# A change to a kernel

A Trainium2 kernel in Tile. Each change is traced through the code before it is run; then its result is given, and at the end why.

## The inputs

From the reference program:

~~~python
D_MODEL = 1024
BATCH = 1
SEQ = 256
DEPTH = 1
MEM_LEN = 256
NSA_HEADS = 8
NSA_GROUPS = 2
NSA_HPG = NSA_HEADS // NSA_GROUPS
NSA_DH = D_MODEL // 16
NSA_WIDTH = NSA_HEADS * NSA_DH
KV_WIDTH = NSA_GROUPS * NSA_DH
CMP_LEN = 32
CMP_STRIDE = 16
SEL_BLOCK = 64
SEL_TOP = 16
WINDOW = 512
NSA_QBLOCK = 64
CONV_WIDTH = D_MODEL // 2
CONV_K = 31
GLA_HEADS = 4
GLA_DK = D_MODEL // 16
GLA_DV = D_MODEL // 8
GLA_RANK = 16
GLA_TAU = 16.0
GLA_CHUNK = 64
REL_BUCKETS = 32
REL_MAX_DIST = 128
XA_HEADS = 4
XA_DH = D_MODEL // XA_HEADS
N_EXPERTS = 32
TOP_K = 4
D_EXPERT = D_MODEL
SWIGLU_ALPHA = 1.702
SWIGLU_LIMIT = 7.0
MOE_BLOCK = 128
N_BRANCH = 3
BRANCH_WIDTH = D_MODEL // 2
DEEPNORM_ALPHA = (2 * DEPTH) ** 0.25
DEEPNORM_BETA = (8 * DEPTH) ** -0.25
IN_SIZES = (NSA_WIDTH, 6 * KV_WIDTH, 3 * NSA_HEADS, 2 * CONV_WIDTH,
            GLA_HEADS * GLA_DK, GLA_HEADS * GLA_DK, GLA_HEADS * GLA_DV, GLA_RANK,
            GLA_HEADS * GLA_DV, N_BRANCH * D_MODEL)
~~~

The reference program's inputs, by name, type and shape:

~~~text
x: float32 [1, 256, 1024]
mem: float32 [1, 256, 1024]
rel_bias: float32 [32, 8]
w_in: float32 [1, 1024, 6952]
cmp_pe: float32 [1, 2, 32, 64]
cmp_w1: float32 [1, 2, 32, 64, 64]
cmp_b1: float32 [1, 2, 64]
cmp_w2: float32 [1, 2, 64, 64]
conv_w: float32 [1, 31, 512]
conv_b: float32 [1, 512]
conv_norm_g: float32 [1, 512]
conv_norm_b: float32 [1, 512]
gla_gate_w: float32 [1, 16, 256]
gla_gate_b: float32 [1, 256]
gla_norm_g: float32 [1, 128]
w_branch: float32 [1, 3, 512, 1024]
w_out: float32 [1, 1024, 1024]
xa_wq: float32 [1, 1024, 1024]
xa_wkv: float32 [1, 1024, 2048]
xa_wo: float32 [1, 1024, 1024]
router_w: float32 [1, 1024, 32]
router_b: float32 [1, 32]
expert_w_gu: float32 [1, 32, 1024, 2048]
expert_b_gu: float32 [1, 32, 2048]
expert_w_down: float32 [1, 32, 1024, 1024]
expert_b_down: float32 [1, 32, 1024]
norm_g: float32 [1, 3, 1024]
norm_b: float32 [1, 3, 1024]
~~~

## The kernel

This version passes the check below. Parts that the changes do not touch are left out, as marked.

~~~python
import math
from contextlib import ExitStack
import numpy as np
import concourse.bass as bass
import concourse.tile as tile
from concourse import mybir
import concourse._compat as _compat
def _warn_once_fixed(msg, *args, **kwargs):
    kwargs.pop("level", None)
_compat.warn_once_per_call_stack = _warn_once_fixed
_compat.log.warn_once_per_call_stack = _warn_once_fixed
try:
    bass.log.warn_once_per_call_stack = _warn_once_fixed
except Exception:
    pass
F32 = mybir.dt.float32
F32R = mybir.dt.float32r
I32 = mybir.dt.int32
U32 = mybir.dt.uint32
AF = mybir.ActivationFunctionType
ALU = mybir.AluOpType
AX = mybir.AxisListType
ENG = mybir.EngineType
PSUM = bass.MemoryType.PSUM
DRAM = bass.MemoryType.DRAM
P = 128
S = 256
D = 1024
E = 32
CAP = 64
ALPHA = 2.0 ** 0.25
NEG = -1.0e30
TAPS = 31
NCMP = 15
R0 = 6
RM = 12
class Front:
    def __init__(self, tc, I, dbg):
        self.tc, self.nc, self.I, self.dbg = tc, tc.nc, I, dbg
    def dump(self, name, ap):
        if self.dbg and name in self.dbg:
            self.nc.sync.dma_start(self.dbg[name], ap)
    def copy(self, out, in_, scale=1.0):
        self.nc.scalar.activation(out, in_, AF.Copy, scale=scale)
    def split(self, h, l, src):
        self.copy(h, src)
        self.nc.vector.tensor_sub(l, src, h.bitcast(F32))
    def transpose(self, out, in_):
        k = in_.shape[0]
        self.nc.tensor.transpose(out, in_, self.ident[0:k, 0:k])
    def bank(self):
        return self.ps_s.tile([P, 512], F32, name="s")
    def wslot(self, w, r0, c0, n, pair=False):
        t = self.ring.tile([P, 4, 512], F32, name="w")
        self.nc.sync.dma_start(t[:, :, :n], w[r0:r0 + 512, c0:c0 + n].rearrange("(j p) c -> p j c", p=P))
        h = self.wsp.tile([P, 4, 512], F32R, name="wh")
        l = self.wsp.tile([P, 4, 512], F32R, name="wl")
        if pair:
            for j in range(4):
                hv, lv = (a[:, j, :].rearrange("p (i g d) -> p i g d", i=4, g=2) for a in (h, l))
                self.split(hv, lv, t[:, j, :].rearrange("p (g i d) -> p i g d", g=2, i=4))
        else:
            self.split(h[:, :, :n], l[:, :, :n], t[:, :, :n])
        return h, l
    def project(self, w, c0, n, outs, x, nslots=2, pair=False):
        nc = self.nc
        xh, xl = x
        nb = 1 + max(o[0] for o in outs)
        banks = []
        for b in range(nb):
            bk = self.ps_b.tile([P, 512], F32, name="big")
            banks.append(bk)
        seen = set()
        for s in range(nslots):
            wh, wl = self.wslot(w, s * 512, c0, n, pair)
            for j in range(4):
                kt = s * 4 + j
                last = kt == nslots * 4 - 1
                for o in outs:
                    b, off = o[0], o[1]
                    if o[2] == 'T':
                        ops = ((o[3](wh, j), xh[:, kt, :]), (o[3](wh, j), xl[:, kt, :]), (o[3](wl, j), xh[:, kt, :]))
                        dst = banks[b][:, off:off + S]
                    else:
                        t = o[4]
                        ts = slice(t * P, t * P + P)
                        a, z = o[3]
                        ops = ((xh[:, kt, ts], wh[:, j, a:z]), (xh[:, kt, ts], wl[:, j, a:z]), (xl[:, kt, ts], wh[:, j, a:z]))
                        dst = banks[b][:, off:off + z - a]
                    for i, (l, r) in enumerate(ops):
                        nc.tensor.matmul(dst, l, r, start=(b not in seen), stop=(last and i == 2), skip_group_check=True)
                        seen.add(b)
        return banks
    @staticmethod
    def col(a):
        return lambda w, j: w[:, j, a:a + P]
    def projT(self, w, c0, x, nslots=2, pair=False):
        return self.project(w, c0, 512, [(m // 2, (m % 2) * S, 'T', self.col(m * P)) for m in range(4)], x, nslots, pair)
    def projN(self, w, c0, x, nslots=2):
        return self.project(w, c0, 512, [(t, 0, 'N', (0, 512), t) for t in range(2)], x, nslots)
    def to_T(self, pool, nat, nk, name, nbufs=None):
        h = pool.tile([P, nk, S], F32R, name=name + "h", bufs=nbufs)
        l = pool.tile([P, nk, S], F32R, name=name + "l", bufs=nbufs)
        for k2 in range(nk // 2):
            b = self.bank()
            for k in range(2):
                for t in range(2):
                    self.transpose(b[:, k * S + t * P:k * S + t * P + P],
                                   nat[:, t, (k2 * 2 + k) * P:(k2 * 2 + k) * P + P])
            v = b[:].rearrange("p (k t) -> p k t", k=2)
            self.split(h[:, 2 * k2:2 * k2 + 2, :], l[:, 2 * k2:2 * k2 + 2, :], v)
        return h, l
    def bcast_rows(self, dst, src):
        n = src.shape[-1]
        self.nc.scalar.dma_start(dst, bass.AP(tensor=src.tensor, offset=src.offset, ap=[[0, P], [1, n]]))
    def consts(self, cst):
        nc, I = self.nc, self.I
        self.ident = cst.tile([P, P], F32, name="ident")
        self.ones = cst.tile([P, P], F32, name="ones")
        nc.vector.memset(self.ones[:], 1.0)
        nc.gpsimd.affine_select(out=self.ident[:], in_=self.ones[:], pattern=[[-1, P]], compare_op=ALU.is_equal,
                                fill=0.0, base=0, channel_multiplier=1)
        self.nhalf = cst.tile([P, 8], F32, name="nhalf")
        nc.vector.memset(self.nhalf[:], -0.5)
    def rpow(self, pool, out, in_, eps, n):
        v = pool.tile([P, 8], F32, name="rp")
        self.nc.vector.tensor_scalar_add(v[:, :n], in_, eps)
        self.nc.gpsimd.tensor_tensor(out=out, in0=v[:, :n], in1=self.nhalf[:, :n], op=ALU.pow)
    def norm(self, pool, r, out, gb):
        nc = self.nc
        st = pool.tile([P, 2, 6], F32, name="st")
        for c in range(2):
            nc.vector.bn_stats(st[:, c, :], r[:, c * 512:c * 512 + 512])
        mv = pool.tile([P, 2], F32, name="mv")
        nc.vector.bn_aggr(mv[:], st[:])
        rs = pool.tile([P, 1], F32, name="rs")
        self.rpow(pool, rs[:], mv[:, 1:2], 1e-5, 1)
        nc.vector.tensor_scalar(out, r, mv[:, 0:1], rs[:, 0:1], op0=ALU.subtract, op1=ALU.mult)
        nc.vector.tensor_mul(out, out, gb[:, 0, :])
        nc.vector.tensor_add(out, out, gb[:, 1, :])
    def rel_table(self, pool):
        nc, I = self.nc, self.I
        rel = pool.tile([33, 8], F32, name="rel")
        nc.vector.memset(rel[:], NEG)
        nc.scalar.dma_start(rel[0:32, :], I['rel_bias'])
        oh = pool.tile([33, 512], F32, name="oh")
        nc.scalar.dma_start(oh[:], I['onehot'])
        q = pool.tile([P, 8, 512], F32, name="relq")
        for h in range(8):
            b = self.bank()
            nc.tensor.matmul(b[:], rel[:, h:h + 1].to_broadcast([33, P]), oh[:], start=True, stop=True)
            if h % 2:
                nc.vector.tensor_copy(q[:, h, :], b[:])
            else:
                self.copy(q[:, h, :], b[:])
        skew = self.dram.tile([P, 8, 512], F32, name="skew")
        nc.scalar.dma_start(skew[:], q[:])
        return skew
    def rel_wide(self, wide, skew):
        d = skew[:]
        self.nc.scalar.dma_start(wide[:], bass.AP(tensor=d.tensor, offset=d.offset + 127,
                                                  ap=[[8 * 512 - 1, P], [512, 8], [1, 384]]))
    def conv_in(self, pool):
        nc, I = self.nc, self.I
        w = I['w_in']
        rows = pool.tile([34, 512], F32, name="crow")
# ... lines 167 to 170 left out
        self.cp = cp = pool.tile([P, 4, 34], F32, name="cp")
# ... lines 172 to 175 left out
        u = pool.tile([P, 4, 30 + S], F32, name="cu")
        nc.vector.memset(u[:, :, 0:30], 0.0)
        sg = pool.tile([P, 4, S], F32, name="csg")
# ... lines 179 to 186 left out
    def conv_out(self, pool, opool):
        nc = self.nc
        u, cp = self.cu, self.cp
        y = pool.tile([P, 4, S], F32, name="cy")
# ... lines 191 to 195 left out
        omean = pool.tile([P, P], F32, name="omean")
# ... lines 197 to 201 left out
        sq = pool.tile([P, 4, S], F32, name="csg")
# ... lines 203 to 207 left out
        rs = pool.tile([P, 2], F32, name="crs")
# ... lines 209 to 215 left out
        sg = pool.tile([P, 4, S], F32, name="csg")
        nc.scalar.activation(sg[:], y[:], AF.Sigmoid)
        nc.vector.tensor_mul(y[:], y[:], sg[:])
        h = opool.tile([P, 4, S], F32R, name="boh")
        l = opool.tile([P, 4, S], F32R, name="bol")
        self.split(h[:], l[:], y[:])
        self.dump('conv', y[:])
        return h, l
    def gla_in(self, keep, pool):
        nc, I = self.nc, self.I
        w = I['w_in']
        self.gq = pool.tile([P, 2, S], F32, name="gq")
        self.gk = pool.tile([P, 2, S], F32, name="gk")
# ... lines 229 to 231 left out
        self.gv = pool.tile([P, 2, 512], F32, name="gv")
# ... lines 233 to 235 left out
        gg = pool.tile([P, P], F32, name="gg")
        self.bcast_rows(gg[:], I['gla_norm_g'])
        self.sgr = pool.tile([P, 2, 512], F32, name="sgr")
# ... lines 239 to 244 left out
    def misc_in(self, keep, pool):
        nc, I = self.nc, self.I
        w = I['w_in']
        mw = pool.tile([P, 8, 40], F32, name="mw")
        nc.scalar.dma_start(mw[:, :, 0:16], w[:, 3352:3368].rearrange("(j p) c -> p j c", p=P))
        nc.scalar.dma_start(mw[:, :, 16:40], w[:, 1280:1304].rearrange("(j p) c -> p j c", p=P))
        mh = pool.tile([P, 8, 40], F32R, name="mh")
        ml = pool.tile([P, 8, 40], F32R, name="ml")
# ... lines 253 to 262 left out
        ga = pool.tile([P, 2, 16], F32, name="ga")
        nc.vector.tensor_copy(ga[:], v[:, :, 0:16])
        self.ng = keep.tile([P, 2, 8, 3], F32, name="ng")
# ... lines 266 to 269 left out
        gaT = pool.tile([16, S], F32, name="gaT")
        nc.vector.tensor_copy(gaT[:], b[0:16, 0:S])
        gw = pool.tile([16, S], F32, name="gw")
# ... lines 273 to 276 left out
        z = pool.tile([P, 2, S], F32, name="gz")
        for m in range(2):
            nc.vector.tensor_scalar_add(z[:, m, :], b[:, m * S:m * S + S], self.rowc[:, m:m + 1])
        az = pool.tile([P, 2, S], F32, name="ge")
# ... lines 281 to 284 left out
        self.gB = pool.tile([P, 2, 2, P], F32, name="gB")
# ... lines 286 to 289 left out
    def gla(self, pool, opool):
        nc, I = self.nc, self.I
        lm = pool.tile([P, 6, P], I32, name="lm")
        nc.scalar.dma_start(lm[:], I['levels'])
        at = pool.tile([P, 2, 4, P], F32, name="gat")
        ax = pool.tile([P, 2, 2, P], F32, name="gax")
        nc.vector.memset(at[:], 0.0)
        B = self.gB[:].rearrange("p m t s -> p (m t s)")
        q = self.gq[:].rearrange("p m t -> p (m t)")
        k = self.gk[:].rearrange("p m t -> p (m t)")
        for lev in range(-1, 8):
            if lev < 0:
                L = R = None
            else:
# ... lines 304 to 306 left out
                dd = pool.tile([P, 512], F32, name="gd", bufs=2)
                xx = pool.tile([P, 512], F32, name="gx", bufs=3)
# ... lines 309 to 353 left out
        oc = pool.tile([P, 2, 512], F32, name="goc")
        for t in range(2):
# ... lines 356 to 362 left out
            ss = pool.tile([P, 4], F32, name="gss")
            junk = pool.tile([P, P], F32, name="junk")
# ... lines 365 to 367 left out
            rs = pool.tile([P, 4], F32, name="grs")
# ... lines 369 to 373 left out
        self.dump('gla', oc[:])
        return self.to_T(opool, oc, 4, "bo")
    def nsa_in(self, pool):
        nc, I = self.nc, self.I
        w = I['w_in']
        self.nq = pool.tile([P, 4, S], F32, name="nq")
# ... lines 380 to 382 left out
        pe = pool.tile([16, 2, P], F32, name="pe")
        for kv in range(2):
            nc.scalar.dma_start(pe[:, kv, :], I['cmp_pe'][kv].rearrange("(a b) d -> a (b d)", b=2))
        b = self.bank()
        for kv in range(2):
            self.transpose(b[:, kv * 16:kv * 16 + 16], pe[:, kv, :])
        peT = pool.tile([P, 2, 16], F32, name="peT")
        nc.vector.tensor_copy(peT[:], b[:, 0:32].rearrange("p (a l) -> p a l", a=2))
        b = self.project(w, 512, 512, [(0, 0, 'T', self.col(0)), (0, S, 'T', self.col(P)), (1, 0, 'T', self.col(2 * P)),
                                       (1, S, 'N', (384, 512), 0), (1, S + P, 'N', (384, 512), 1)], self.x)
        self.nk = pool.tile([P, 2, S], F32, name="nk")
        self.nv = pool.tile([P, 2, 2, P], F32, name="nv")
        blk = pool.tile([P, 2, 16, 2, NCMP], F32, name="blk")
        for kv in range(2):
            for g in range(2):
                for lp in range(2):
                    src = b[0][g * 64:g * 64 + 64, kv * S + lp:kv * S + lp + 1]
                    src = bass.AP(tensor=src.tensor, offset=src.offset, ap=[src.ap[0], [2, 16], [16, NCMP]])
                    rr = slice(lp * 64, lp * 64 + 64)
                    nc.vector.tensor_add(blk[rr, kv, :, g, :], src, peT[rr, kv, :, None].to_broadcast([64, 16, NCMP]))
        self.copy(self.nk[:, 0, :], b[1][:, 0:S])
        self.copy(self.nv[:, 0], b[1][:, S:].rearrange("p (t c) -> p t c", t=2))
# ... lines 405 to 407 left out
        w1 = self.ring.tile([P, 2, 16, 64], F32, name="w")
        for kv in range(2):
            nc.sync.dma_start(w1[:, kv], I['cmp_w1'][kv].rearrange("(a b) d e -> (b d) a e", b=2))
        w2 = pool.tile([P, 64], F32, name="cw2")
        nc.scalar.dma_start(w2[:], I['cmp_w2'].rearrange("k d e -> (k d) e"))
        b = self.bank()
        for kv in range(2):
            for a in range(16):
                nc.tensor.matmul(b[kv * 64:kv * 64 + 64, 0:30], w1[:, kv, a, :], blk[:, kv, a].rearrange("p g c -> p (g c)"),
                                 start=(a == 0), stop=(a == 15), skip_group_check=True)
        y = pool.tile([P, 30], F32, name="cmy")
        nc.vector.tensor_scalar_add(y[:], b[:, 0:30], self.rowc[:, 2:3])
        t2 = pool.tile([P, 30], F32, name="cmt")
# ... lines 421 to 433 left out
        self.kc = pool.tile([P, NCMP], F32, name="kc")
        nc.vector.tensor_copy(self.kc[:], b[:, 0:NCMP])
        self.vc = pool.tile([NCMP, P], F32, name="vc")
        nc.vector.tensor_copy(self.vc[:], b2[0:NCMP, 0:P])
    def nsa(self, pool, opool, wide):
        nc = self.nc
        oa = pool.tile([P, 2, 512], F32, name="noa")
        for t in range(2):
            ts = slice(t * P, t * P + P)
            for br in range(3):
                acc = self.bank()
                sums = pool.tile([P, 8], F32, name="nsum")
                for g in range(2):
# ... lines 447 to 451 left out
                    s = pool.tile([P, 4, 16] if br == 0 else [P, 4, S], F32, name="nsc" if br == 0 else "ns", bufs=3)
# ... lines 453 to 462 left out
                    mx = pool.tile([P, 4], F32, name="nmx")
# ... lines 464 to 470 left out
                    for j in range(1 if br == 0 else t + 1):
# ... lines 472 to 475 left out
                        pt = pool.tile([P, 4, P], F32, name="npt", bufs=3)
# ... lines 477 to 486 left out
                cf = pool.tile([P, 8], F32, name="ncf")
# ... lines 488 to 496 left out
                else:
                    tmp = pool.tile([P, 8, 64], F32, name="ntmp")
                    nc.vector.tensor_mul(tmp[:], av, cb)
                    nc.vector.tensor_add(ov, ov, tmp[:])
        self.dump('nsa', oa[:])
        return self.to_T(opool, oa, 4, "bo")
    def merge(self, pool, merged, br, o, first, last, mh, ml):
        nc, I = self.nc, self.I
        for half in range(2):
            g = pool.tile([P, 4, S], F32, name="mg")
# ... lines 507 to 510 left out
            for i in range(2):
# ... lines 512 to 516 left out
                else:
                    nc.vector.tensor_mul(gi, gi, v)
                    nc.vector.tensor_add(merged[:, ms, :], merged[:, ms, :], gi)
                if last:
                    self.split(mh[:, ms, :], ml[:, ms, :], merged[:, ms, :])
    def out_norm(self, pool, w, o, res, out, gb):
# ... lines 523 to 525 left out
        for c in range(4):
            bk = self.ps_b.tile([P, 512], F32, name="big")
# ... lines 528 to 543 left out
    def mem_kv(self, pool, kT, v):
        nc, I = self.nc, self.I
        mem = self.ring.tile([P, 2, D], F32, name="w")
# ... lines 547 to 556 left out
    def xattn(self, pool, x1, kT, v):
        nc, I = self.nc, self.I
        x1T = self.to_T(pool, x1, 8, "xo")
        q = pool.tile([P, 8, S], F32, name="xq")
# ... lines 561 to 564 left out
        pt = pool.tile([P, 4, 2, S], F32, name="xpt")
        for t in range(2):
            ts = slice(t * P, t * P + P)
            p = pool.tile([P, 4, S], F32, name="xp", bufs=2)
            mx = pool.tile([P, 4], F32, name="xmx", bufs=2)
            sm = pool.tile([P, 4], F32, name="xsm", bufs=2)
# ... lines 571 to 584 left out
            for h in range(4):
                nc.vector.tensor_scalar_mul(p[:, h, :], p[:, h, :], sm[:, h:h + 1])
            for mt in range(2):
                b = self.bank()
                for h in range(4):
                    self.transpose(b[:, h * P:h * P + P], p[:, h, mt * P:mt * P + P])
                src = b[:].rearrange("p (h q) -> p h q", h=4)
                if mt:
                    self.copy(pt[:, :, mt, ts], src)
                else:
                    nc.vector.tensor_copy(pt[:, :, mt, ts], src)
        oh = pool.tile([P, 8, S], F32R, name="xoh")
        ol = pool.tile([P, 8, S], F32R, name="xol")
        for h in range(4):
            b = self.bank()
            for dt in range(2):
                for mt in range(2):
                    nc.tensor.matmul(b[:, dt * S:dt * S + S], v[:, mt, h * S + dt * P:h * S + dt * P + P], pt[:, h, mt, :],
                                     start=(mt == 0), stop=(mt == 1))
            self.split(oh[:, 2 * h:2 * h + 2, :], ol[:, 2 * h:2 * h + 2, :], b[:].rearrange("p (k t) -> p k t", k=2))
        return oh, ol
class Moe:
    def __init__(self, f, ring_of):
        self.f, self.nc, self.tc, self.I = f, f.nc, f.tc, f.I
        self.ring_of = ring_of
    def route(self, cst, wk, x2):
        nc, I, f = self.nc, self.I, self.f
        rw = wk.tile([P, 8, E], F32, name="rw", bufs=1)
        nc.scalar.dma_start(rw[:], I['router_w'].rearrange("(j p) e -> p j e", p=P))
        rb = wk.tile([P, E], F32, name="rb", bufs=1)
        f.bcast_rows(rb[:], I['router_b'])
        ioe = cst.tile([P, E], F32, name="ioe")
        nc.gpsimd.iota(ioe[:], pattern=[[1, E]], base=0, channel_multiplier=0, allow_small_or_imprecise_dtypes=True)
        tri = wk.tile([P, P], F32, name="tri", bufs=1)
        nc.gpsimd.affine_select(out=tri[:], in_=f.ones[:], pattern=[[1, P]], compare_op=ALU.is_gt, fill=0.0, base=0,
                                channel_multiplier=-1)
        xT = wk.tile([P, 8, S], F32, name="x2T", bufs=1)
        for k2 in range(4):
            b = f.bank()
            for k in range(2):
                for t in range(2):
                    f.transpose(b[:, k * S + t * P:k * S + t * P + P], x2[:, t, (k2 * 2 + k) * P:(k2 * 2 + k) * P + P])
            src = b[:].rearrange("p (k t) -> p k t", k=2)
            if k2 % 2:
                nc.vector.tensor_copy(xT[:, 2 * k2:2 * k2 + 2, :], src)
            else:
                f.copy(xT[:, 2 * k2:2 * k2 + 2, :], src)
        self.G = G = cst.tile([P, 2, E], F32, name="G")
        M = wk.tile([P, 2, E], F32, name="M", bufs=1)
        for t in range(2):
            b = f.bank()
            for kt in range(8):
                nc.tensor.matmul(b[:, 0:E], xT[:, kt, t * P:t * P + P], rw[:, kt, :], start=(kt == 0), stop=(kt == 7))
            lg = wk.tile([P, E], F32, name="lg")
            nc.vector.tensor_add(lg[:], b[:, 0:E], rb[:])
            m8 = wk.tile([P, 8], F32, name="m8")
            nc.vector.max(m8[:], lg[:])
            i8 = wk.tile([P, 8], U32, name="i8")
            nc.vector.max_index(i8[:], m8[:], lg[:])
            fi = wk.tile([P, 4], F32, name="fi")
            nc.vector.tensor_copy(fi[:], i8[:, 0:4])
            nm = wk.tile([P, 1], F32, name="nm")
            nc.vector.tensor_scalar_mul(nm[:], m8[:, 0:1], -1.0)
            ex = wk.tile([P, 4], F32, name="ex")
            sm = wk.tile([P, 1], F32, name="sm")
            nc.scalar.activation(ex[:], m8[:, 0:4], AF.Exp, bias=nm[:, 0:1], accum_out=sm[:])
            nc.vector.reciprocal(sm[:], sm[:])
            nc.vector.tensor_scalar_mul(ex[:], ex[:], sm[:, 0:1])
            for k in range(4):
                if k == 0:
                    nc.vector.tensor_scalar(G[:, t, :], ioe[:], fi[:, 0:1], ex[:, 0:1], op0=ALU.is_equal, op1=ALU.mult)
                    nc.vector.tensor_scalar(M[:, t, :], ioe[:], fi[:, 0:1], None, op0=ALU.is_equal)
                else:
                    tg = wk.tile([P, E], F32, name="tg")
                    nc.vector.tensor_scalar(tg[:], ioe[:], fi[:, k:k + 1], ex[:, k:k + 1], op0=ALU.is_equal, op1=ALU.mult)
                    nc.vector.tensor_add(G[:, t, :], G[:, t, :], tg[:])
                    nc.vector.scalar_tensor_tensor(M[:, t, :], ioe[:], fi[:, k:k + 1], M[:, t, :], op0=ALU.is_equal, op1=ALU.add)
        self.posm = posm = cst.tile([P, 2, E], F32, name="posm")
        b = f.bank()
        nc.tensor.matmul(b[:, 0:E], tri[:], M[:, 0, :], start=True, stop=True)
        nc.tensor.matmul(b[:, E:2 * E], tri[:], M[:, 1, :], start=True, stop=False)
        nc.tensor.matmul(b[:, E:2 * E], f.ones[:], M[:, 0, :], start=False, stop=True)
        nc.tensor.matmul(b[0:1, 2 * E:3 * E], f.ones[:, 0:1], M[:, 0, :], start=True, stop=False)
        nc.tensor.matmul(b[0:1, 2 * E:3 * E], f.ones[:, 0:1], M[:, 1, :], start=False, stop=True)
        nc.vector.tensor_scalar_add(posm[:], b[:, 0:2 * E].rearrange("p (t e) -> p t e", t=2), 1.0)
        nc.vector.tensor_mul(posm[:], posm[:], M[:])
        nc.vector.tensor_scalar_add(posm[:], posm[:], -1.0)
        self.cnt = cst.tile([1, E], I32, name="cnt")
        nc.vector.tensor_copy(self.cnt[:], b[0:1, 2 * E:3 * E])
    def load(self, e):
        W = []
        for k in range(8):
            w = self.ring_of()
            self.nc.sync.dma_start(w[:].rearrange("p a b -> p (a b)"), self.I['expert_w_gu'][e, k * P:k * P + P, :])
            W.append(w[:].rearrange("p a b -> p (a b)"))
        for k in range(4):
            w = self.ring_of()
            self.nc.sync.dma_start(w[:].rearrange("p a b -> p (a b)").rearrange("p (j d) -> p j d", j=2),
                                   self.I['expert_w_down'][e, k * 2 * P:(k + 1) * 2 * P, :].rearrange("(j p) d -> p j d", p=P))
            W.append(w[:].rearrange("p a b -> p (a b)"))
        return W
    def setup(self, cst, wk, pm, y, x2h, x2l):
        nc, I, f = self.nc, self.I, self.f
        self.y, self.wk, self.pm, self.x2h, self.x2l = y, wk, pm, x2h, x2l
        self.io = cst.tile([P, CAP], F32, name="io")
        nc.gpsimd.iota(self.io[:], pattern=[[1, CAP]], base=0, channel_multiplier=0, allow_small_or_imprecise_dtypes=True)
        self.bg = cst.tile([P, 2 * D], F32, name="bg")
        nc.gpsimd.memset(self.bg[:], 0.0)
        nc.scalar.dma_start(self.bg[0:E, :], I['expert_b_gu'])
        bd = wk.tile([P, D], F32, name="bd", bufs=1)
        nc.gpsimd.memset(bd[:], 0.0)
        nc.scalar.dma_start(bd[0:E, :], I['expert_b_down'])
        GT = wk.tile([P, 2, P], F32, name="GT", bufs=1)
        nc.gpsimd.memset(GT[:], 0.0)
        b = pm.tile([P, 512], F32, name="m")
        for t in range(2):
            f.transpose(b[0:E, t * P:t * P + P], self.G[:, t, :])
        nc.vector.tensor_copy(GT[0:E], b[0:E, 0:S].rearrange("p (t q) -> p t q", t=2))
        for t in range(2):
            for c in range(2):
                nc.tensor.matmul(y[:, t, c, :], GT[:, t, :], bd[:, c * 512:c * 512 + 512], start=True, stop=False,
                                 skip_group_check=True)
    def block(self, e, blk, W, last):
        nc, f, wk, pm, y = self.nc, self.f, self.wk, self.pm, self.y
        pe = wk.tile([P, 2, CAP], F32R, name="pe")
        for t in range(2):
            nc.vector.tensor_scalar(pe[:, t, :], self.io[:], float(CAP * blk), self.posm[:, t, e:e + 1], op0=ALU.add,
                                    op1=ALU.is_equal)
        pf = pe[:].bitcast(F32)
        pg = wk.tile([P, 2, 2, CAP], F32, name="pg")
        for t in range(2):
            nc.vector.tensor_scalar_mul(pg[:, t], pf[:, t, None, :].to_broadcast([P, 2, CAP]), self.G[:, t, e:e + 1])
        b = pm.tile([P, 512], F32, name="m")
        for t in range(2):
            f.transpose(b[:, t * P:t * P + P], pg[:, t].rearrange("p a s -> p (a s)"))
        pgT = wk.tile([P, 2, P], F32, name="pgT")
        f.copy(pgT[:], b[:, 0:S].rearrange("p (t q) -> p t q", t=2))
        b = pm.tile([P, 512], F32, name="m")
        for d in range(8):
            ds_ = slice(d * P, d * P + P)
            for i, (x, t) in enumerate(((self.x2h, 0), (self.x2l, 0), (self.x2h, 1), (self.x2l, 1))):
                nc.tensor.matmul(b[:, d * CAP:d * CAP + CAP], x[:, t, ds_], pe[:, t, :], start=(i == 0), stop=(i == 3))
        xT = wk.tile([P, 8, CAP], F32, name="xT")
        nc.vector.tensor_copy(xT[:], b[:].rearrange("p (d s) -> p d s", d=8))
        gu = self.pgu.tile([P, 2, 512], F32, name="gu")
        for k in range(9):
            for c in range(4):
                h, j = c % 2, c // 2
                cs = slice(c * 512, c * 512 + 512)
                if k == 0:
                    l, r = f.ident[:, e:e + 1].to_broadcast([P, CAP]), self.bg[:, cs]
                else:
                    l, r = xT[:, k - 1, :], W[k - 1][:, cs]
                nc.tensor.matmul(gu[64 * h:64 * h + 64, j, :], l, r, start=(k == 0), stop=(k == 8), skip_group_check=True)
        gc = wk.tile([P, 512], F32, name="gc")
        nc.vector.tensor_scalar_min(gc[:], gu[:, 0, :], 7.0)
        sg = wk.tile([P, 512], F32, name="sg")
        nc.scalar.activation(sg[:], gc[:], AF.Sigmoid, scale=1.702)
        uc = wk.tile([P, 512], F32, name="uc")
        nc.vector.tensor_scalar(uc[:], gu[:, 1, :], 7.0, -7.0, op0=ALU.min, op1=ALU.max)
        nc.vector.tensor_mul(gc[:], gc[:], sg[:])
        nc.vector.scalar_tensor_tensor(uc[:], uc[:], 1.0, gc[:], op0=ALU.add, op1=ALU.mult)
        b = pm.tile([P, 512], F32, name="m")
        for j in range(4):
            f.transpose(b[:, j * P:j * P + P], uc[:, j * P:j * P + P])
        hT = wk.tile([P, 4, 2, CAP], F32, name="hT")
        nc.vector.tensor_copy(hT[:], b[:].rearrange("p (j h s) -> p j h s", j=4, h=2))
        pd = self.pgu.tile([P, 512], F32, name="pd")
        for k in range(8):
            h, j = k // 4, k % 4
            for c in range(2):
                nc.tensor.matmul(pd[64 * c:64 * c + 64, :], hT[:, j, h, :],
                                 W[8 + k // 2][:, (k % 2) * D + c * 512:(k % 2) * D + c * 512 + 512],
                                 start=(k == 0), stop=(k == 7), skip_group_check=True)
        ye = wk.tile([P, 512], F32, name="ye")
        f.copy(ye[:], pd[:])
        for t in range(2):
            for c in range(2):
                nc.tensor.matmul(y[:, t, c, :], pgT[64 * c:64 * c + 64, t, :], ye[64 * c:64 * c + 64, :], start=False,
                                 stop=last, skip_group_check=True)
    def run(self, ne=E):
        nc, tc = self.nc, self.tc
        for e in range(ne):
            W = self.load(e)
            self.block(e, 0, W, e == ne - 1)
            n = nc.values_load(self.cnt[0:1, e:e + 1], engines=[ENG.PE, ENG.Activation, ENG.DVE], min_val=0, max_val=S)
            with tc.If(n > CAP):
                self.block(e, 1, W, e == ne - 1)
                with tc.If(n > 2 * CAP):
                    self.block(e, 2, W, e == ne - 1)
                    self.block(e, 3, W, e == ne - 1)
def hybrid_layer(tc, I, out, dbg=None, stop=None, ne=E):
    nc = tc.nc
    f = Front(tc, I, dbg)
    left, right = "left", "right"
    with ExitStack() as top:
        cst = top.enter_context(tc.tile_pool(name="cst", bufs=1))
        f.ring = top.enter_context(tc.tile_pool(name="ring", bufs=R0, side="right"))
        f.dram = top.enter_context(tc.tile_pool(name="dram", bufs=1, space=DRAM))
        f.consts(cst)
        front = ExitStack()
        f.ps_b = front.enter_context(tc.tile_pool(name="ps_b", bufs=4, space=PSUM))
        f.ps_s = front.enter_context(tc.tile_pool(name="ps_s", bufs=4, space=PSUM))
        f.wsp = front.enter_context(tc.tile_pool(name="wsp", bufs=2))
        mix = ExitStack()
        keep = mix.enter_context(tc.tile_pool(name="keep", bufs=1))
        xn = f.ring.tile([P, 2, D], F32, name="w")
        xv = I['x'].rearrange("(t p) d -> p t d", p=P)
        for t in range(2):
            nc.sync.dma_start(xn[:, t, :], xv[:, t, :])
        f.x = f.to_T(keep, xn, 8, "x")
        rows3 = keep.tile([3, P], F32, name="rows3")
        nc.scalar.dma_start(rows3[0:2, :], I['gla_gate_b'].rearrange("a (m p) -> (a m) p", p=P))
        nc.scalar.dma_start(rows3[2:3, :], I['cmp_b1'].rearrange("k d -> (k d)")[None, :])
        f.rowc = keep.tile([P, 3], F32, name="rowc")
        b = f.bank()
        f.transpose(b[:, 0:3], rows3[:])
        nc.vector.tensor_copy(f.rowc[:], b[:, 0:3])
        with tc.tile_pool(name="relp", bufs=1) as relp:
            skew = f.rel_table(relp)
        outs = mix.enter_context(tc.tile_pool(name="outs", bufs=2))
        conv = ExitStack()
        glap = conv.enter_context(tc.tile_pool(name="glap", bufs=1))
        convp = conv.enter_context(tc.tile_pool(name="convp", bufs=1))
        f.conv_in(convp)
        f.misc_in(keep, glap)
        f.gla_in(keep, glap)
        ob = f.conv_out(convp, outs)
        oc = f.gla(glap, outs)
        conv.close()
        nsap = ExitStack()
        np_ = nsap.enter_context(tc.tile_pool(name="nsap", bufs=1, reuse_waits="tile"))
        wide = np_.tile([P, 8, 384], F32, name="wide")
        f.rel_wide(wide, skew)
        f.nsa_in(np_)
        mgp = nsap.enter_context(tc.tile_pool(name="mgp", bufs=2, reuse_waits="tile"))
        merged = keep.tile([P, 8, S], F32, name="merged")
        f.merge(mgp, merged, 1, ob, True, False, None, None)
        oa = f.nsa(np_, outs, wide)
        f.merge(mgp, merged, 2, oc, False, False, None, None)
        mh = keep.tile([P, 8, S], F32R, name="xh")
        ml = keep.tile([P, 8, S], F32R, name="xl")
        f.merge(mgp, merged, 0, oa, False, True, mh, ml)
        nsap.close()
        x2pool = top.enter_context(tc.tile_pool(name="x2p", bufs=1, side="right", reuse_waits="tile"))
        x2h = x2pool.tile([P, 2, D], F32R, name="x2h")
        x2l = x2pool.tile([P, 2, D], F32R, name="x2l")
        x1p = ExitStack()
        x1 = x1p.enter_context(tc.tile_pool(name="x1p", bufs=1, side="right", reuse_waits="tile")).tile([P, 2, D], F32, name="x1")
        with tc.tile_pool(name="resp", bufs=1, reuse_waits="tile") as rp:
            gb = rp.tile([P, 2, D], F32, name="gb")
            f.bcast_rows(gb[:, 0, :], I['norm_g'][0:1, :])
            f.bcast_rows(gb[:, 1, :], I['norm_b'][0:1, :])
            res = rp.tile([P, 2, D], F32, name="res")
            nc.scalar.dma_start(res[:], xv)
            f.out_norm(rp, I['w_out'], (mh, ml), res, x1, gb)
        f.dump('x1', x1[:])
        mix.close()
        xa = ExitStack()
        xap = xa.enter_context(tc.tile_pool(name="xap", bufs=1, reuse_waits="tile"))
        kT = xap.tile([P, 8, S], F32, name="kT")
        v = xap.tile([P, 2, D], F32, name="v")
        f.mem_kv(xap, kT, v)
        o = f.xattn(xap, x1, kT, v)
        gb = xap.tile([P, 2, D], F32, name="xgb")
        f.bcast_rows(gb[:, 0, :], I['norm_g'][1:2, :])
        f.bcast_rows(gb[:, 1, :], I['norm_b'][1:2, :])
        x2 = xap.tile([P, 2, D], F32, name="x2")
        f.out_norm(xap, I['xa_wo'], o, x1, x2, gb)
        f.dump('x2', x2[:])
        for t in range(2):
            f.split(x2h[:, t, :], x2l[:, t, :], x2[:, t, :])
        seq = [0]
        moe = Moe(f, None)
        with tc.tile_pool(name="rtp", bufs=2, reuse_waits="tile") as rtp:
            moe.route(cst, rtp, x2)
        xa.close()
        x1p.close()
        front.close()
        mo = ExitStack()
        mcst = mo.enter_context(tc.tile_pool(name="mcst", bufs=1, reuse_waits="tile"))
        wk = mo.enter_context(tc.tile_pool(name="wk", bufs=2, reuse_waits="tile"))
        moe.pgu = mo.enter_context(tc.tile_pool(name="pgu", bufs=1, space=PSUM))
        pm = mo.enter_context(tc.tile_pool(name="pm", bufs=1, space=PSUM))
        yp = mo.enter_context(tc.tile_pool(name="yp", bufs=1, space=PSUM))
        y = yp.tile([P, 2, 2, 512], F32, name="y")
        with tc.tile_pool(name="stp", bufs=1, reuse_waits="tile") as stp:
            moe.setup(mcst, stp, pm, y, x2h, x2l)
        moe.wk = wk
        rm = ExitStack()
        rmp = rm.enter_context(tc.tile_pool(name="rmp", bufs=RM, reuse_waits="tile"))
        def ring_of():
            i = seq[0] % (R0 + RM)
            seq[0] += 1
            if i < R0:
                w = f.ring.tile([P, 4, 512], F32, name="w")
            else:
                w = rmp.tile([P, 4, 512], F32, name="w2")
            return w
        moe.ring_of = ring_of
        moe.run(ne)
        rm.close()
        with tc.tile_pool(name="fin", bufs=2, reuse_waits="tile") as fp:
            gb = fp.tile([P, 2, D], F32, name="fgb", bufs=1)
            f.bcast_rows(gb[:, 0, :], I['norm_g'][2:3, :])
            f.bcast_rows(gb[:, 1, :], I['norm_b'][2:3, :])
            for t in range(2):
                r = fp.tile([P, D], F32, name="fr")
                o = fp.tile([P, D], F32, name="fo")
                for c in range(2):
                    cs = slice(c * 512, c * 512 + 512)
                    nc.vector.scalar_tensor_tensor(r[:, cs], x2h[:, t, cs].bitcast(F32), ALPHA, y[:, t, c, :],
                                                   op0=ALU.mult, op1=ALU.add)
                    nc.vector.scalar_tensor_tensor(r[:, cs], x2l[:, t, cs].bitcast(F32), ALPHA, r[:, cs],
                                                   op0=ALU.mult, op1=ALU.add)
                f.norm(fp, r[:], o[:], gb)
                nc.sync.dma_start(out[t * P:t * P + P, :], o[:])
        mo.close()
_INS = ['x', 'mem', 'rel_bias', 'w_in', 'cmp_pe', 'cmp_w1', 'cmp_b1', 'cmp_w2', 'conv_w', 'conv_b', 'conv_norm_g',
        'conv_norm_b', 'gla_gate_w', 'gla_gate_b', 'gla_norm_g', 'w_branch', 'w_out', 'xa_wq', 'xa_wkv', 'xa_wo',
        'router_w', 'router_b', 'expert_w_gu', 'expert_b_gu', 'expert_w_down', 'expert_b_down', 'norm_g', 'norm_b']
_ROWS = {'conv_b', 'conv_norm_g', 'conv_norm_b', 'gla_gate_b', 'gla_norm_g', 'router_b'}
def _constants():
    m = np.arange(512)
    dist = 255 - m
    n = np.maximum(dist, 0)
    ratio = np.log(np.maximum(n, 1).astype(np.float32) / np.float32(16)) / np.float32(math.log(8))
    large = 16 + (ratio * np.float32(16)).astype(np.int32)
    bucket = np.where(n < 16, n, np.minimum(large, 31))
    bucket = np.where(dist < 0, 32, bucket)
    onehot = (np.arange(33)[:, None] == bucket[None, :]).astype(np.float32)
    s, t = np.arange(P)[:, None], np.arange(P)[None, :]
    levels = [s == t]
    for lev in range(5):
        w = 1 << lev
        levels.append((s // (2 * w) == t // (2 * w)) & (s % (2 * w) < w) & (t % (2 * w) >= w))
    levels = np.ascontiguousarray(np.stack(levels, 1).astype(np.int32))
    return {'onehot': onehot, 'levels': levels}
def _arrays(inputs):
    arrays = {}
    for name in _INS:
        a = np.ascontiguousarray(inputs[name])
        if name != 'rel_bias':
            a = a[0]
        if name in _ROWS:
            a = a[None, :]
        arrays[name] = np.ascontiguousarray(a)
    arrays.update(_constants())
    return arrays
def kernel(**inputs):
    import concourse.bacc as _bacc
    import concourse.tile as _tile
    from concourse.bass_utils import run_bass_kernel_spmd as _run
    nc = _bacc.Bacc("TRN2", target_bir_lowering=False, num_devices=1)
    arrays, aps = {}, {}
    for name, a in _arrays(inputs).items():
        arrays[f"in_{name}_dram"] = a
        aps[name] = nc.dram_tensor(f"in_{name}_dram", a.shape, mybir.dt.from_np(a.dtype), kind="ExternalInput").ap()
    out = nc.dram_tensor("out_0_dram", (1, S, D), F32, kind="ExternalOutput").ap()
    with _tile.TileContext(nc) as tc:
        hybrid_layer(tc, aps, out[0])
    r = _run(nc, [arrays], core_ids=[0])
    return r.results[0]["out_0_dram"]
~~~

## The check

Each version is built for the chip and then run in the instruction-level simulator with its race detector on. The run must end, and the outputs must be finite and agree with the reference within bounds. A version can fail by a data race, a semaphore race, a deadlock, NaN or inf, wrong values, a read of memory that it has not written, or a refusal by the build. The simulator fills memory that was never written with NaN and refuses most reads of bytes that still belong to an earlier tile. Tile gives a tile its slot at its first write; tiles of one tag take their slots in the order in which the code first writes them, while other ready work may be reordered; a deadlock over slots is found when the kernel is built. The race detector takes semaphore waits and drains, with what follows from them, as order. Queue order serves between TensorE's matmuls and transposes, except in the row-tile case below; on another engine it does not order a compute instruction's write after an earlier compute instruction's read, whatever the distance. It also counts as data races, when nothing orders them, two engines on one PSUM bank and 32-partition quadrant, reads included; two matmuls from different row tiles of one tiling mode into one bank and quadrant; and two Pool instructions in which different Q7 cores both read or both write the same 16 partitions, the cores being counted from each operand's start partition. A wait on an engine's compute instruction covers its earlier compute instructions. Most reads of SBUF or PSUM bytes last written under another tensor's name are refused, padding included.

## Change 1, to the kernel above

~~~diff
--- before.py
+++ after.py
@@ -704,8 +704,8 @@
             for c in range(2):
                 nc.tensor.matmul(y[:, t, c, :], GT[:, t, :], bd[:, c * 512:c * 512 + 512], start=True, stop=False,
                                  skip_group_check=True)
-    def block(self, e, blk, W, last):
-        nc, f, wk, pm, y = self.nc, self.f, self.wk, self.pm, self.y
+    def gather(self, e, blk):
+        nc, f, wk, pm = self.nc, self.f, self.wk, self.pm
         pe = wk.tile([P, 2, CAP], F32R, name="pe")
         for t in range(2):
             nc.vector.tensor_scalar(pe[:, t, :], self.io[:], float(CAP * blk), self.posm[:, t, e:e + 1], op0=ALU.add,
@@ -726,6 +726,9 @@
                 nc.tensor.matmul(b[:, d * CAP:d * CAP + CAP], x[:, t, ds_], pe[:, t, :], start=(i == 0), stop=(i == 3))
         xT = wk.tile([P, 8, CAP], F32, name="xT")
         nc.vector.tensor_copy(xT[:], b[:].rearrange("p (d s) -> p d s", d=8))
+        return pgT, xT
+    def up(self, e, W, xT):
+        nc, f = self.nc, self.f
         gu = self.pgu.tile([P, 2, 512], F32, name="gu")
         for k in range(9):
             for c in range(4):
@@ -736,6 +739,9 @@
                 else:
                     l, r = xT[:, k - 1, :], W[k - 1][:, cs]
                 nc.tensor.matmul(gu[64 * h:64 * h + 64, j, :], l, r, start=(k == 0), stop=(k == 8), skip_group_check=True)
+        return gu
+    def act(self, gu):
+        nc, f, wk, pm = self.nc, self.f, self.wk, self.pm
         gc = wk.tile([P, 512], F32, name="gc")
         nc.vector.tensor_scalar_min(gc[:], gu[:, 0, :], 7.0)
         sg = wk.tile([P, 512], F32, name="sg")
@@ -749,7 +755,10 @@
             f.transpose(b[:, j * P:j * P + P], uc[:, j * P:j * P + P])
         hT = wk.tile([P, 4, 2, CAP], F32, name="hT")
         nc.vector.tensor_copy(hT[:], b[:].rearrange("p (j h s) -> p j h s", j=4, h=2))
-        pd = self.pgu.tile([P, 512], F32, name="pd")
+        return hT
+    def down(self, e, W, hT, pgT, last):
+        nc, f, wk, pm, y = self.nc, self.f, self.wk, self.pm, self.y
+        pd = pm.tile([P, 512], F32, name="m")
         for k in range(8):
             h, j = k // 4, k % 4
             for c in range(2):
@@ -762,17 +771,26 @@
             for c in range(2):
                 nc.tensor.matmul(y[:, t, c, :], pgT[64 * c:64 * c + 64, t, :], ye[64 * c:64 * c + 64, :], start=False,
                                  stop=last, skip_group_check=True)
+    def block(self, e, blk, W, last):
+        pgT, xT = self.gather(e, blk)
+        self.down(e, W, self.act(self.up(e, W, xT)), pgT, last)
     def run(self, ne=E):
         nc, tc = self.nc, self.tc
+        nxt = self.gather(0, 0)
         for e in range(ne):
             W = self.load(e)
-            self.block(e, 0, W, e == ne - 1)
+            last = e == ne - 1
+            pgT, xT = nxt
+            gu = self.up(e, W, xT)
+            if not last:
+                nxt = self.gather(e + 1, 0)
+            self.down(e, W, self.act(gu), pgT, last)
             n = nc.values_load(self.cnt[0:1, e:e + 1], engines=[ENG.PE, ENG.Activation, ENG.DVE], min_val=0, max_val=S)
             with tc.If(n > CAP):
-                self.block(e, 1, W, e == ne - 1)
+                self.block(e, 1, W, last)
                 with tc.If(n > 2 * CAP):
-                    self.block(e, 2, W, e == ne - 1)
-                    self.block(e, 3, W, e == ne - 1)
+                    self.block(e, 2, W, last)
+                    self.block(e, 3, W, last)
 def hybrid_layer(tc, I, out, dbg=None, stop=None, ne=E):
     nc = tc.nc
     f = Front(tc, I, dbg)
@@ -865,7 +883,7 @@
         mcst = mo.enter_context(tc.tile_pool(name="mcst", bufs=1, reuse_waits="tile"))
         wk = mo.enter_context(tc.tile_pool(name="wk", bufs=2, reuse_waits="tile"))
         moe.pgu = mo.enter_context(tc.tile_pool(name="pgu", bufs=1, space=PSUM))
-        pm = mo.enter_context(tc.tile_pool(name="pm", bufs=1, space=PSUM))
+        pm = mo.enter_context(tc.tile_pool(name="pm", bufs=2, space=PSUM))
         yp = mo.enter_context(tc.tile_pool(name="yp", bufs=1, space=PSUM))
         y = yp.tile([P, 2, 2, 512], F32, name="y")
         with tc.tile_pool(name="stp", bufs=1, reuse_waits="tile") as stp:
~~~

### Trace

1. The diff, hunk by hunk.
- Hunk 1: `block` is cut, its head becomes `gather(e, blk)`. Tags `pe`, `pg`, `pgT`, `xT` in `wk` (bufs=2) and `m` in `pm`.
- Hunk 2: `gather` returns `pgT, xT`; `up` begins, with `gu` [P, 2, 512] in `pgu` (bufs=1).
- Hunk 3: `up` returns `gu`; `act` begins, with tags `gc`, `sg`, `uc`, `hT` and one `m` tile.
- Hunk 4: `down` begins; `pd` moves from tag `pd` in `pgu` to tag `m` in `pm`.
- Hunk 5: `block` is rebuilt from the four parts. `run` gathers expert 0 before the loop and gathers expert e+1 between `up(e)` and `act`, so `nxt` stays live across the `tc.If` blocks of expert e.
- Hunk 6: `pm` goes from bufs=1 to bufs=2.

All of `Moe` and `hybrid_layer` is printed; the omitted parts are not touched.

2. PSUM space. `front.close()` has freed `ps_b` and `ps_s`. Before: `gu` 2 banks, `pd` 1, `m` 1, `y` [P, 2, 2, 512] 4, total 8. After: `gu` 2, `m` 2, `y` 4, total 8. The Trainium skill, "PSUM — Partial Sum Buffer", gives 8 banks of 2 KiB per partition, so the new layout fits exactly. No SBUF tile is added and no SBUF pool changes its `bufs`.

3. Tag `m`, main path. Order of first writes for e = 0: gather(0) transposes, gather(0) matmuls, gather(1) transposes, gather(1) matmuls, act transposes, `pd`. Each one has a single evacuating reader: `f.copy(pgT[:], ...)`, `tensor_copy(xT[:], ...)`, `tensor_copy(hT[:], ...)`, `f.copy(ye[:], pd[:])`. Can a reader need a later `m` tile? `pgT(1)` needs a `pgT` slot, `xT(1)` an `xT` slot, which step 5 counts. `hT` and `ye` need only slots of expert e−1, whose readers come earlier. The two banks are enough.

4. `pd` in a bank that other `m` tiles used. It is written by `matmul(pd[64 * c:64 * c + 64, :], ..., start=(k == 0), stop=(k == 7))`. c = 0 covers partitions 0–63, c = 1 covers 64–127, so the two groups sit in different quadrants and each clears only its own bits at k = 0. All 128 partitions × 512 columns are written under `pd` before `f.copy(ye[:], pd[:])`. No stale byte is read, and the operands stay legal: TensorE writes PSUM, ScalarE reads it.

5. Tags `pgT` and `xT`, main path, two slots each.
- Before the loop: pgT(0,0), xT(0,0) take slot A.
- e = 0: `up` reads xT(0,0); `gather(1, 0)` writes pgT(1,0), xT(1,0) into slot B; `down` reads pgT(0,0) in `matmul(y[:, t, c, :], pgT[64 * c:64 * c + 64, t, :], ...)`. Slot A is then free.
- e = 15: xT(16,0) needs a slot; xT(15,0) holds one, the other is free since its readers ran earlier. The same holds for `pgT`.
- e = 31: `last` is true, no gather, `nxt` is consumed.

At most two tiles of each tag are live outside the branches, which matches bufs=2. `pe` and `pg` die inside `gather`.

6. The branches, the new situation. On entry to `tc.If(n > CAP)` at e = 0, pgT(1,0) and xT(1,0) are live: their readers are `up(1, ...)` and `down(1, ...)` after the branch. Inside, `block(0, 1)`, `block(0, 2)`, `block(0, 3)` each allocate a `pgT` and an `xT` of the same tags. Question: does one of these land in slot B, or wait for it for ever?
- Under a fixed rotation, block 1 would take A and block 2 would take B, which is held until after the branch: a cycle or an overwrite.
- Tile assigns a slot from the free pool at a tile's first write, and a tile is released after all its accessors. Slot B is not free, so block 1 takes A.
- xT(0,2) is written by `tensor_copy(xT[:], ...)` and needs A. xT(0,1) is read by the `up` matmuls of block 1, which need `gu` (one slot, released after `act` of the main path) and `W`. None of these depends on block 2, so A comes back.
- pgT(0,2) needs A, held by pgT(0,1) until the four `y` matmuls of block 1, which lie in the outer branch before the nested `tc.If`. That branch is scheduled as a unit, so they precede it.

One free slot serves blocks 1 and 2.

7. Blocks 2 and 3 share one nested branch, where ready work can be reordered. Question: can gather(0,3) run ahead and hold both `m` banks while block 2 still needs one? The gather(0,3) transposes tile would wait on pgT(0,3), which waits for slot A, which needs `pd` of block 2, an `m` tile. The code order of `m` is: gather 2 (two tiles), act 2, `pd` 2, gather 3 (two tiles). Tiles of one tag are first written in code order, so gather 3's `m` tiles come after `pd` 2 has its bank. With `pd` 2 in one bank, gather 3's transposes take the other; `f.copy(pgT[:], ...)` of block 3 then waits for the `y` matmuls of block 2, which need `ye` 2 from ScalarE. `ye` 2 depends only on `pd` 2, and the copy into pgT(0,3) gets no slot before the release, so it is placed after `ye` 2 on that queue. `pe` 3 and `pg` 3 may run early; both of their slots are free in the branch. No cycle forms.

8. Values. `gather(e + 1, 0)` reads `self.io`, `self.posm[:, t, e:e + 1]`, `self.G`, `x2h`, `x2l`, all written before `run` and never rewritten. The index e+1 reaches 31 at most, inside E = 32. `pgT, xT = nxt` is unpacked before `nxt` is rebound, so `down(e, ...)` gets expert e's `pgT`. `gather(0, 0)` uses `self.wk`, set to the `wk` pool by `moe.wk = wk` before `moe.run(ne)`. When a branch is taken, it writes slot A only, so expert e+1 reads its own data.

9. Accumulation bits. The `gu` group of expert e is in `pgu`'s banks, gather(e+1)'s groups in `pm`'s banks, and `y` in `yp`'s. A `start=True` clears bits only in its own bank, as "PSUM — Partial Sum Buffer" states, so the interleaving disturbs neither `gu` nor `y`. In the gather bank each d group finishes its four matmuls before the next `start`.

10. Neighbours and bank conflicts. VectorE reading `gu` in `act` now overlaps TensorE writing an `m` tile; these are different live tiles in different banks. The `y` matmuls from row tiles 0 and 64 go to `y[:, t, 0]` and `y[:, t, 1]`, separate banks, and their PE neighbours write `m` tiles (`pd` among them) or `gu`, again other banks. No instruction or manual wait is removed; Tile derives the waits from tile accesses. The weight ring sees the same twelve loads per expert into 18 slots.

11. Weighing. No fault follows from the printed lines. The riskiest new access is the read of `xT` and `pgT` from `nxt` after branches that allocate three more tiles of each tag with one slot spare. It is closed by `wk` having bufs=2, by free-pool allocation, and by the code order of tag `m` putting `pd = pm.tile([P, 512], F32, name="m")` of block 2 ahead of gather 3. The remaining risk is how the build treats a slot held across nested branches, which would show as a deadlock at build; the Trainium skill does not say. The forecast is a pass.

Verdict before the run: it passes the check (chance of passing: 66 in 100).

### Result

The version deadlocked.

~~~text
DeadlockException: Deadlock detected!
Tile w_4847 (needed by I-4848, InstDMACopy from kernel.py::678) is waiting for a slot of tag 'w' (without tag= or offset=, a tile's tag is its name) of pool 'ring' (bufs=6); all of that tag's slots are held by w_4313, w_4315, w_4317, w_4319, w_4321, w_4323.
Tile pgT_4480 (needed by I-4470, BassTileConditionalBlock from kernel.py::789) is waiting for a slot of tag 'pgT' (without tag= or offset=, a tile's tag is its name) of pool 'wk' (bufs=2); only 1 of that tag's slots is held (by pgT_4383), but this control-flow block can't start until as many are free as its body uses.
Tile w2_5357 (needed by I-5358, InstDMACopy from kernel.py::678) is waiting for a slot of tag 'w2' (without tag= or offset=, a tile's tag is its name) of pool 'rmp' (bufs=12); all of that tag's slots are held by w2_4325, w2_4327, w2_4329, w2_4331, w2_4333, w2_4335, w2_4835, w2_4837, w2_4839, w2_4841, w2_4843, w2_4845.
If the tiles on a line above must be live at the same time, raise bufs= for their tag or give some of them another tag.
  line 962, in kernel: with _tile.TileContext(nc) as tc:
~~~

## Trying a fix

The `pgT` line is the root: `pgT_4480`, needed by the conditional block at line 789, waits although only `pgT_4383` holds one of two slots, because the block cannot start until as many slots are free as its body uses. `gather(e + 1, 0)` puts `nxt` in tags `pgT` and `xT`, and `nxt` is read only after `tc.If(n > CAP)`, whose body allocates three tiles of each tag. One slot is thus held past the block and the block wants both. The `w` and `w2` lines follow: the block still reads `W`. The change's line `nxt = self.gather(e + 1, 0)` set it off. The block needs its own slots; raising `bufs` to 3 might only let its three tiles claim three. Separate tags for the prefetched `pgT` and `xT` free both.

~~~diff
--- before.py
+++ after.py
@@ -705,5 +705,5 @@
                 nc.tensor.matmul(y[:, t, c, :], GT[:, t, :], bd[:, c * 512:c * 512 + 512], start=True, stop=False,
                                  skip_group_check=True)
-    def gather(self, e, blk):
+    def gather(self, e, blk, sfx=""):
         nc, f, wk, pm = self.nc, self.f, self.wk, self.pm
         pe = wk.tile([P, 2, CAP], F32R, name="pe")
@@ -718,5 +718,5 @@
         for t in range(2):
             f.transpose(b[:, t * P:t * P + P], pg[:, t].rearrange("p a s -> p (a s)"))
-        pgT = wk.tile([P, 2, P], F32, name="pgT")
+        pgT = wk.tile([P, 2, P], F32, name="pgT" + sfx)
         f.copy(pgT[:], b[:, 0:S].rearrange("p (t q) -> p t q", t=2))
         b = pm.tile([P, 512], F32, name="m")
@@ -725,5 +725,5 @@
             for i, (x, t) in enumerate(((self.x2h, 0), (self.x2l, 0), (self.x2h, 1), (self.x2l, 1))):
                 nc.tensor.matmul(b[:, d * CAP:d * CAP + CAP], x[:, t, ds_], pe[:, t, :], start=(i == 0), stop=(i == 3))
-        xT = wk.tile([P, 8, CAP], F32, name="xT")
+        xT = wk.tile([P, 8, CAP], F32, name="xT" + sfx)
         nc.vector.tensor_copy(xT[:], b[:].rearrange("p (d s) -> p d s", d=8))
         return pgT, xT
@@ -777,5 +777,5 @@
     def run(self, ne=E):
         nc, tc = self.nc, self.tc
-        nxt = self.gather(0, 0)
+        nxt = self.gather(0, 0, "n")
         for e in range(ne):
             W = self.load(e)
@@ -784,5 +784,5 @@
             gu = self.up(e, W, xT)
             if not last:
-                nxt = self.gather(e + 1, 0)
+                nxt = self.gather(e + 1, 0, "n")
             self.down(e, W, self.act(gu), pgT, last)
             n = nc.values_load(self.cnt[0:1, e:e + 1], engines=[ENG.PE, ENG.Activation, ENG.DVE], min_val=0, max_val=S)
~~~

Tags `pgTn` and `xTn` hold the prefetched tiles, so no tile of a tag that the block's body allocates outlives it; `pe`, `pg` and both `m` banks are released by gather's own readers. Two slots of 1 KiB and two of 2 KiB add 6 KiB per partition, bringing the pools live in `moe.run` from about 199 to 205 KiB against 208. The tight space and a race hidden behind the deadlock remain risks, but a pass is likely. Chance of passing: 84 in 100.

The patched version passed the check.

The run confirms that separate tags for the prefetched tiles let every block start; it was a simulator run, not one on a chip. It does not test the `pgT` and `xT` renames apart, so the need for the second is not proven. The patch cures the fault and adds no order: the prefetch before `act` stays, and two more slots per tag are its price. The code shows no other tag that the branch's body allocates held across the branch.

## Why change 1 failed

The deciding rule comes from the message: for a tag of which its body uses only tiles that it allocates itself, as with `pgT` and `xT` here, a control-flow block starts only when as many slots of that tag are free as its body uses. Taking one slot in turn inside the body does not meet that. Before the change each `pgT` and `xT` was consumed inside its own `block`, so both slots came free before the branch.

On a chip. The build stops while the instructions are being ordered, so no program exists and nothing reaches a chip.

The trace in hindsight. Step 6 reached the right place and closed it wrongly: "One free slot serves blocks 1 and 2." It treated tiles inside a branch like straight-line tiles, each taking slot A once the previous one was released. What a branch needs at entry was not checked, although the same step says "That branch is scheduled as a unit".

The passing kernel entered every branch with both slots free, so it gave no support for running the body on one.

Step 7's "No cycle forms" examined order inside a block that never starts. Step 8's "it writes slot A only" rests on the same assumption as step 6. Step 11 named a build deadlock as the remaining risk, yet called the read from `nxt` closed by bufs=2 and "free-pool allocation", and forecast a pass. Step 5's count of two live tiles outside the branches holds. The patched version keeps that count, under tags that the branches do not use.

To carry over. When a prefetch keeps a tile live across a `tc.If` whose body allocates tiles of the same tag, count the slots free at the branch's entry against what the body uses, nested branches included. With one of the tag's two slots held from outside, reuse of the other in turn inside the body did not let the block start.
